# A change to a kernel

A Trainium2 kernel in Tile. Each change is traced through the code before it is run; then its result is given, and at the end why.

## The inputs

From the reference program:

~~~python
D_MODEL = 1024
BATCH = 1
SEQ = 512
DEPTH = 1
DEC_BATCH = 1
DEC_SEQ = 1024
PAST_LEN = 128
GRID_W = 64
HEAD_DIM = 64
A_HEADS = 8
A_KV_HEADS = 2
A_GROUP = A_HEADS // A_KV_HEADS
B_HEADS = 8
NA_ROWS_MAX = 8
NA_COLS = 16
Q_BLOCK = 128
D_FF = 4 * D_MODEL
ROPE_THETA = 10000.0
ALPHA = (2 * DEPTH) ** 0.25
BETA = (8 * DEPTH) ** -0.25
EPS = 1e-6
A_Q = A_HEADS * HEAD_DIM
A_KV = A_KV_HEADS * HEAD_DIM
B_W = B_HEADS * HEAD_DIM
N_IN = A_Q + 2 * A_KV + 3 * B_W + 2 * D_MODEL
SPLIT_POINTS = [A_Q, A_Q + A_KV, A_Q + 2 * A_KV, A_Q + 2 * A_KV + B_W,
                A_Q + 2 * A_KV + 2 * B_W, A_Q + 2 * A_KV + 3 * B_W,
                A_Q + 2 * A_KV + 3 * B_W + D_MODEL]
RPB_R = 2 * NA_ROWS_MAX - 1
RPB_C = 2 * NA_COLS - 1
kernel_name = "hybrid_gqa_natten_deepnorm_encoder"
_drawn_inputs = setup_inputs
def setup_inputs(seed: int = 0) -> dict:
    key = jax.random.key(seed)
    ks = jax.random.split(key, 20)
    f32 = jnp.float32
    nrm = lambda k, shape, s: jax.random.normal(k, shape, f32) * s
    return {
        "x_prompt": nrm(ks[0], (BATCH, SEQ, D_MODEL), 1.0),
        "x_sample": nrm(ks[1], (DEC_BATCH, DEC_SEQ, D_MODEL), 1.0),
        "c_prompt": nrm(ks[2], (BATCH, D_MODEL), 1.0),
        "c_sample": nrm(ks[3], (DEC_BATCH, D_MODEL), 1.0),
        "w_ada": nrm(ks[4], (DEPTH, D_MODEL, 6 * D_MODEL), 0.5 * D_MODEL ** -0.5),
        "b_ada": nrm(ks[5], (DEPTH, 6 * D_MODEL), 0.02),
        "w_in": nrm(ks[6], (DEPTH, D_MODEL, N_IN), D_MODEL ** -0.5),
        "q_norm_a": 1.0 + nrm(ks[7], (DEPTH, HEAD_DIM), 0.05),
        "k_norm_a": 1.0 + nrm(ks[8], (DEPTH, HEAD_DIM), 0.05),
        "rpb_b": nrm(ks[9], (DEPTH, B_HEADS, RPB_R, RPB_C), 0.1),
        "w_out_a": nrm(ks[10], (DEPTH, A_Q, D_MODEL), A_Q ** -0.5),
        "w_out_b": nrm(ks[11], (DEPTH, B_W, D_MODEL), B_W ** -0.5),
        "w_out": nrm(ks[12], (DEPTH, D_MODEL, D_MODEL), BETA * D_MODEL ** -0.5),
        "ln_mix_g": 1.0 + nrm(ks[13], (DEPTH, D_MODEL), 0.05),
        "ln_mix_b": nrm(ks[14], (DEPTH, D_MODEL), 0.02),
        "w_ff1": nrm(ks[15], (DEPTH, D_MODEL, D_FF), D_MODEL ** -0.5),
        "w_ff2": nrm(ks[16], (DEPTH, D_FF, D_MODEL), BETA * D_FF ** -0.5),
        "ln_ff_g": 1.0 + nrm(ks[17], (DEPTH, D_MODEL), 0.05),
        "ln_ff_b": nrm(ks[18], (DEPTH, D_MODEL), 0.02),
    }
def setup_inputs(seed=0):
    import zlib
    import numpy as np
    out = dict(_drawn_inputs(seed))
    spreads = {}
    factors = {'q_norm_a': 8.0, 'k_norm_a': 8.0, 'rpb_b': 8.0, 'ln_mix_b': 2.807, 'ln_ff_b': 2.909}
    for name, (base, spread) in spreads.items():
        noise = np.random.default_rng([zlib.crc32(name.encode()), seed]).standard_normal(out[name].shape)
        drawn = base * np.exp(spread * noise) if base else spread * noise
        out[name] = __import__('jax').numpy.asarray(drawn.astype(out[name].dtype))
    for name, factor in factors.items():
        out[name] = (out[name] * factor).astype(out[name].dtype)
    return out
~~~

## The kernel

This version passes the check below. Parts that the changes do not touch are left out, as marked.

~~~python
# ... lines 1 to 4 stand in the diff
from concourse import mybir
from concourse.masks import make_identity
from concourse._compat import with_exitstack
F32 = mybir.dt.float32
F32R = mybir.dt.float32r
BF16 = mybir.dt.bfloat16
AF = mybir.ActivationFunctionType
ALU = mybir.AluOpType
AX = mybir.AxisListType
P = 128
D = 1024
KT = D // P
CH = 512
TT = CH // P
GW = 64
HD = 64
FF = 4096
ALPHA = 2.0 ** 0.25
EPS = 1e-6
KC0 = (0, 8, 24, 32)
RPB_W = 1009
# ... lines 26 to 35 stand in the diff
        self.ctx, self.tc, self.nc, self.a = ctx, tc, tc.nc, a
    @staticmethod
    def weave(*gens):
        live = [[0.0, i, g] for i, g in enumerate(gens)]
        while live:
            e = min(live)
            try:
# ... lines 43 to 48 stand in the diff
        def rest():
            yield first
            yield from g
        return rest()
    @staticmethod
    def chain(*parts):
        total, done = float(sum(w for _, w in parts)), 0.0
        for g, w in parts:
            for x in g:
                yield (done + w * x) / total
            done += w
    def pool(self, name, side="left", bufs=1, **kw):
        st = ExitStack()
        p = st.enter_context(self.tc.tile_pool(name=name, bufs=bufs, side=side, reuse_waits="tile", **kw))
        return p, st
    def wunit(self, src, pool=None, tag="", bufs=4, gain=None, raws=None, engine=None):
# ... lines 65 to 68 left out
            raw = self.W.tile([P, D], F32, tag="wraw", name="wraw", bufs=3)
# ... lines 70 to 72 left out
        hi = (pool or self.W).tile([P, D], F32R, tag="whi" + tag, name="whi", bufs=bufs)
        lo = (pool or self.W).tile([P, D], F32R, tag="wlo" + tag, name="wlo", bufs=bufs)
        nc.scalar.activation(hi, raw, AF.Copy)
        (engine or nc.vector).tensor_tensor(lo, raw, hi, op=ALU.subtract)
        return hi, lo
    def stream(self, srcs, ahead=AHEAD, **kw):
        srcs, units = list(srcs), []
        for i in range(len(srcs)):
            while len(units) < min(i + 1 + ahead, len(srcs)):
                units.append(self.wunit(srcs[len(units)], **kw))
            yield units[i]
    def load_twice(self, dst, src):
        for h in range(2):
            self.nc.sync.dma_start(dst[h * 64:(h + 1) * 64].bitcast(F32), src)
    def mm3(self, out, l, r, start, stop):
        mm = self.nc.tensor.matmul
# ... lines 89 to 96 stand in the diff
    def rstd_steps(self, pool, out, var, scale, n):
        nc = self.nc
        ve = pool.tile([P, n], F32, tag="rs_v", name="rs_v", bufs=4)
        t = pool.tile([P, n], F32, tag="rs_t", name="rs_t", bufs=4)
        nc.vector.tensor_scalar(ve, var, scale, EPS, op0=ALU.mult, op1=ALU.add)
# ... lines 102 to 121 left out
            yield
    def ln_stats(self, pool, xts, tag):
        out = []
# ... lines 125 to 142 stand in the diff
        self.ctx.enter_context(_)
        C = self.C
        self.W, W_st = self.pool("wts")
        self.ctx.enter_context(W_st)
        self.dr = self.ctx.enter_context(tc.tile_pool(name="dr", bufs=1, space=bass.MemoryType.DRAM))
        self.ident = C.tile([P, P], F32, name="ident")
        make_identity(nc, self.ident)
# ... lines 150 to 178 left out
        ahead = sums(0)
# ... lines 180 to 206 left out
    def mod_rest(self, n0, n1):
        for nt in range(n0, n1):
            w = self.W.tile([P, D], F32, tag="wraw", name="wraw", bufs=3)
            self.nc.sync.dma_start(w, self.a["wada"][nt - 16])
            self.mod_column(nt, w, self.cpool)
            yield (nt + 1.0 - n0) / (n1 - n0)
# ... lines 213 to 229 left out
    def u_load(self, ch, pool, t):
        seq, t0 = ch
        xt = pool.tile([P, D], F32, tag="xt", name="xt", bufs=8)
        self.nc.sync.dma_start(xt, self.x[seq][t0 + t * P:t0 + (t + 1) * P, :])
        return xt
    def u_norm(self, xts, pool):
        ln = []
        for _ in self.ln_steps(pool, xts, "u", ln):
            yield
        mv, rs = ln
# ... lines 240 to 253 stand in the diff
        for j in range(nu):
            hi, lo = next(ws)
            hv = hi.rearrange("p (k n) -> p k n", n=n)
            lv = lo.rearrange("p (k n) -> p k n", n=n)
            for t in range(TT):
# ... lines 259 to 267 stand in the diff
        for c, U in enumerate(Us):
            for k in range(KT):
                self.mm3(ps[c], (hi[:, k * P:(k + 1) * P], lo[:, k * P:(k + 1) * P]), U[k], k == 0, k == KT - 1)
        return ps
    def stack(self, pool, src, dsts, scale=None, perm=False):
        nc = self.nc
        for j in range(2):
            t = pool.tile([P, CH], F32R, tag="stk", name="stk", bufs=3)
            a, b = (slice(0, 64), slice(64, 128)) if j == 0 else (slice(64, 128), slice(0, 64))
            s = src[a]
            if perm:
                s = s.rearrange("p (r b c) -> p b r c", b=4, c=16)
                v = t.rearrange("p (b r c) -> p b r c", b=4, c=16)
            else:
                v = t
            nc.scalar.activation(v[a], s, AF.Copy, scale=1.0 if scale is None else scale)
            if scale is None:
                nc.vector.tensor_tensor(v[b], s, v[a], op=ALU.subtract)
            else:
                nc.vector.scalar_tensor_tensor(v[b], s, scale, v[a], op0=ALU.mult, op1=ALU.subtract)
            nc.sync.dma_start(dsts[j], t.bitcast(F32))
    def rope_norm(self, pool, rq, rk):
        nc = self.nc
        rs, steps = [], []
        for xs, nh in ((rq, 8), (rk, 2)):
# ... lines 293 to 296 left out
                q = pool.tile([P, 512], F32, tag="rt", name="rt", bufs=2)[:, :nh * HD]
# ... lines 298 to 312 left out
        t2 = pool.tile([P, 512], F32, tag="rt", name="rt", bufs=2)[:, :n]
        cb = cg.unsqueeze(1).broadcast_to([P, nh, HD])
        sb = sg.unsqueeze(1).broadcast_to([P, nh, HD]).rearrange("p h (i two) -> p h i two", two=2)
# ... lines 316 to 322 left out
    def rope_tables(self, pool, t0):
# ... lines 324 to 328 left out
        for nm in ("q_norm", "k_norm"):
# ... lines 330 to 336 left out
            t = pool.tile([P, 2, TT, HD], F32, tag="t" + nm, name="rtab", bufs=1)
            for j in range(2):
                nc.gpsimd.tensor_tensor(t[:, j], cs[:, j], g[:, j].unsqueeze(1).broadcast_to([P, TT, HD]), op=ALU.mult)
# ... lines 340 to 349 stand in the diff
        sl = slice(t0, t0 + CH)
        s = self.scr[seq]
        ws = self.stream([a["wq"][i] for i in range(4)] + [a["wkv"][i] for i in range(2)]
                         + [a["wst"][i] for i in range(8)] + [a["wvb"][i] for i in range(4)])
# ... lines 354 to 362 stand in the diff
            nc.scalar.activation(r, ps[t], AF.Copy)
            rq.append(r)
        rk = []
# ... lines 366 to 374 stand in the diff
            rk.append(r)
            vh = pool.tile([P, 2, 2, HD], F32R, tag="vhl", name="vhl", bufs=2)
            pv = ps[t][:, 128:256].rearrange("p (k d) -> p k d", d=HD)
            nc.scalar.activation(vh[:, :, 0, :], pv, AF.Copy)
            nc.vector.tensor_tensor(vh[:, :, 1, :], pv, vh[:, :, 0, :], op=ALU.subtract)
            r = t0 + t * P
# ... lines 381 to 383 left out
        def q_rope(t):
            q2.append(self.rope(pool, rq[t], 8, rs[0][:, t * 8:t * 8 + 8], tq[:, 0, t], tq[:, 1, t]))
        def k_rope(t):
            k2.append(self.rope(pool, rk[t], 2, rs[1][:, t * 2:t * 2 + 2], tk[:, 0, t], tk[:, 1, t]))
        def q_stack(hp):
            self.pair_stack(pool, q2, hp, [s["qa"][2 * hp + j][:, sl] for j in range(2)])
        def k_stack(_):
            self.pair_stack(pool, k2, 0, [s["ka"][j][:, sl] for j in range(2)])
        todo = {2: [(q_rope, 0)], 3: [(q_rope, 1), (k_rope, 0)], 4: [(q_rope, 2), (k_rope, 1)],
# ... lines 393 to 399 stand in the diff
                self.stack(pool, ps, [s["kb"][2 * (i - 4) + j][:, sl] for j in range(2)], scale=0.125)
            if i == 2:
                rs = next(norm)
            for f, x in todo.get(i, ()):
                f(x)
# ... lines 405 to 415 stand in the diff
            r = t0 // GW + 2 * t
            for hp in range(4):
                for i in range(2):
                    c0 = (r % 4 + i) * GW
                    nc.sync.dma_start(s["vb"][hp][c0:c0 + GW, r // 4], v[i * GW:(i + 1) * GW, hp * P:(hp + 1) * P])
# ... lines 421 to 431 stand in the diff
        T = self.T[seq]
        s = self.scr[seq]
# ... lines 434 to 444 stand in the diff
                V = pool.tile([P, nk, P], F32R, tag="V", name="V", bufs=2)
                nc.sync.dma_start(V.bitcast(F32), s["va"][:, kv * P:(kv + 1) * P].rearrange("(k p) d -> p k d", p=P))
                KV[kv] = (K, V)
            if h not in Qs:
# ... lines 449 to 519 stand in the diff
        s = self.scr[seq]
        rows = T // GW
        nrt = rows // 8
        KR = 12 if nrt > 1 else 8
        ng, NK = KR // 4, KR * 32
        mask = pool.tile([P, nrt * 4, NK], BF16, name="mask")
        nc.gpsimd.dma_start(mask, a["mask%d" % seq])
        heads, vals = {}, {}
        def load(h):
            if h in heads:
                return heads[h]
            if h % 2 == 0:
                V = pool.tile([P, 4, rows // 4, P], F32, tag="V", name="V", bufs=2)
                src = s["vb"][h // 2]
                for i in range(4):
                    vr = V[i * 32:(i + 1) * 32]
                    for b in range(4):
                        c0 = i * GW + KC0[b]
                        nc.sync.dma_start(vr[:, b], src[c0:c0 + 32])
                vals[h // 2] = V
            Q = pool.tile([P, T], F32R, tag="Q", name="Q", bufs=2)
            nc.sync.dma_start(Q.bitcast(F32), s["qb"][h])
            K = []
            for r in range(2):
                k = pool.tile([P, T], F32R, tag=f"K{r}", name="K", bufs=2)
                o = 64 * (r if h % 2 == 0 else 1 - r)
                self.load_twice(k, s["kb"][h][o:o + 64, :])
                K.append(k.rearrange("p (r c) -> p r c", c=GW))
            heads[h] = (Q, K)
            return heads[h]
        def load_bias(h):
            W = pool.tile([P, RPB_W], F32, tag="Wb", name="Wb", bufs=3)
# ... lines 552 to 555 left out
        def bias(h, rt, b):
            W = tables[h]
            ro = 4 * rt - 8 * rt + 7
            f0 = 1471 - 64 * (ro + 4) - (KC0[b] - 16 * b + 15) - 16
            wm = pool.tile([P, NK], F32, tag="wm", name="wm", bufs=4)
            wv = bass.AP(tensor=W.tensor, offset=W.offset + f0, ap=[list(W.ap[0]), [-64, KR], [-1, 32]])
# ... lines 562 to 630 stand in the diff
        nc.vector.scalar_tensor_tensor(x, x, rs, b, op0=ALU.mult, op1=ALU.add)
    def out_merge(self, ch, pool, M):
        nc, a = self.nc, self.a
        seq, t0 = ch
        sl = slice(t0, t0 + CH)
        s = self.scr[seq]
        O = []
        for nm in ("oa", "ob"):
            for k in range(4):
                raw = self.W.tile([P, CH], F32, tag="wraw", name="wraw", bufs=3)
                nc.sync.dma_start(raw, s[nm][k * P:(k + 1) * P, sl])
                oh = pool.tile([P, CH], F32R, tag="oh", name="oh", bufs=8)
                ol = pool.tile([P, CH], F32R, tag="ol", name="ol", bufs=8)
                nc.scalar.activation(oh, raw, AF.Copy)
                nc.vector.tensor_tensor(ol, raw, oh, op=ALU.subtract)
                O.append((oh, ol))
        ws = self.primed(self.stream(a["wab"][n] for n in range(KT)))
        yield 0.0
        for n, (hi, lo) in enumerate(ws):
            ts = []
            for j in range(2):
# ... lines 652 to 658 stand in the diff
                    nc.scalar.activation(g, g, AF.Sigmoid)
                nc.vector.tensor_tensor(g, ps, g, op=ALU.mult)
                ts.append(g)
            nc.gpsimd.tensor_tensor(ts[0], ts[0], ts[1], op=ALU.add)
            mh = pool.tile([P, CH], F32R, tag="mh", name="mh", bufs=8)
            ml = pool.tile([P, CH], F32R, tag="ml", name="ml", bufs=8)
            nc.scalar.activation(mh, ts[0], AF.Copy)
            nc.vector.tensor_tensor(ml, ts[0], mh, op=ALU.subtract)
            M.append((mh, ml))
            yield (n + 1.0) / KT
    def out_mix(self, ch, M, R, pool, cst):
        nc, a = self.nc, self.a
        seq, t0 = ch
        g1 = cst.tile([P, D], F32, tag="g1", name="g1")
        nc.sync.dma_start(g1, self.grow[seq, 0].partition_broadcast(P))
        ws = self.primed(self.stream(a["wo"][i] for i in range(8)))
        yield
        R.extend(pool.tile([P, D], F32, tag="r", name="r", bufs=4) for _ in range(TT))
# ... lines 677 to 695 left out
        seq, t0 = ch
        s = self.scr[seq]
        sl = slice(t0, t0 + CH)
        ln = []
        for i, _ in enumerate(self.ln_steps(pool, R, "o", ln)):
# ... lines 701 to 707 left out
        for i, _ in enumerate(self.ln_steps(pool, R, "p", ln)):
# ... lines 709 to 713 left out
        for kt in range(KT):
# ... lines 715 to 718 left out
        seq, t0 = ch
        U = []
        for k in range(KT):
            raw = self.W.tile([P, CH], F32, tag="wraw", name="wraw", bufs=3)
            nc.sync.dma_start(raw, self.scr[seq]["u2"][k][:, t0:t0 + CH])
            uh = upool.tile([P, CH], F32R, tag="uh" + tag, name="uh", bufs=8)
            ul = upool.tile([P, CH], F32R, tag="ul" + tag, name="ul", bufs=8)
# ... lines 726 to 729 left out
    def ff(self, chs, Us, ws, pool, ypool, cst):
        nc, a = self.nc, self.a
        G = 4
        Y = None
        ng = FF // P // G
        steps, done = float(ng * (G + 1) * len(chs)), 0
# ... lines 736 to 743 left out
                        x1 = self.W.tile([P, D], F32, tag="wraw", name="wraw", bufs=3)
# ... lines 745 to 805 left out
        seq, t0 = ch
# ... lines 807 to 818 left out
    def scratch(self):
        self.scr = []
        for q in range(2):
            T = self.T[q]
            t = lambda nm, sh: self.dr.tile(sh, F32, name=f"{nm}{q}")
            self.scr.append(dict(
                qa=[t(f"qa{h}_", [P, T]) for h in range(8)], ka=[t(f"ka{h}_", [P, T]) for h in range(2)],
                va=t("va_", [T, 2 * P]), qb=[t(f"qb{h}_", [P, T]) for h in range(8)],
                kb=[t(f"kb{h}_", [P, T]) for h in range(8)], vb=[t(f"vb{h}_", [256, T // 256, P]) for h in range(4)],
                g=[t(f"g{i}_", [P, T]) for i in range(16)], oa=t("oa_", [512, T]), ob=t("ob_", [512, T]),
                x1=t("x1_", [T, D]), u2=[t(f"u2{i}_", [P, T]) for i in range(KT)]))
    def run(self):
# ... lines 831 to 833 left out
        self.T = (512, 1024)
        self.setup()
        self.scratch()
        pc = (0, 0)
        scs = [(1, 0), (1, 512)]
        def psum(name, **kw):
# ... lines 840 to 845 stand in the diff
                base = 0.0 if name == "g" else GQ[seq]
                for x in f(seq, tmp, psp):
# ... lines 848 to 854 stand in the diff
        xp, xS_st = self.pool("xt")
        tmp, st = self.pool("pPt")
# ... lines 857 to 863 stand in the diff
            next(first)
            if b >= 3 and b % 2:
                next(proj)
        self.weave(first)
        mp_st.close()
        def lead():
# ... lines 870 to 872 left out
            for i, _ in enumerate(self.u_norm(XS[0], xp)):
                yield 0.8 + 0.02 * i
        def sample_u():
            norm = self.u_norm(XS[1], xp)
            for kt in range(KT):
# ... lines 878 to 923 stand in the diff
        cst, cst_st = self.pool("oc")
        self.lnmg = cst.tile([P, D], F32, name="lnmg")
        self.lnmb = cst.tile([P, D], F32, name="lnmb")
        nc.sync.dma_start(self.lnmg, a["lnmg"].partition_broadcast(P))
        nc.sync.dma_start(self.lnmb, a["lnmb"].partition_broadcast(P))
        chs = [pc] + scs
        R = []
        mix = self.out_mix(pc, M, R, tmp, cst)
        next(mix)
        for i, c in enumerate(chs):
# ... lines 934 to 940 stand in the diff
            if ahead:
                mix = self.out_mix(chs[i + 1], M, R, tmp, cst)
                def merge():
                    for x in ahead:
# ... lines 945 to 951 left out
        hp, h_st = self.pool("fh", side="right")
        yp, y_st = self.pool("fy", side="right")
        late = {}
# ... lines 955 to 957 left out
        ws = self.stream(w1 + w1 + w1[-4:], pool=wp, tag="1", bufs=2, ahead=1)
# ... lines 959 to 967 left out
        US = [self.ff_load(scs[0], late["u"], "s"), self.ff_load(scs[1], upF, "p")]
# ... lines 969 to 983 left out
    nrt = rows // 8
    KR = 12 if nrt > 1 else 8
    m = np.full((P, nrt * 4, KR, 32), NEG, np.float32)
    for rt in range(nrt):
# ... lines 988 to 1039 left out
    got = r.results[0]
    return (got["out_y_prompt"][None], got["out_y_sample"][None])
~~~

## The check

Each version is built for the chip and then run in the instruction-level simulator with its race detector on. The run must end, and the outputs must be finite and agree with the reference within bounds. A version can fail by a data race, a semaphore race, a deadlock, NaN or inf, wrong values, a read of memory that it has not written, or a refusal by the build. The simulator fills memory that was never written with NaN and refuses most reads of bytes that still belong to an earlier tile. Tile gives a tile its slot at its first write; tiles of one tag take their slots in the order in which the code first writes them, while other ready work may be reordered; a deadlock over slots is found when the kernel is built. The race detector takes semaphore waits and drains, with what follows from them, as order. Queue order serves between TensorE's matmuls and transposes, except in the row-tile case below; on another engine it does not order a compute instruction's write after an earlier compute instruction's read, whatever the distance. It also counts as data races, when nothing orders them, two engines on one PSUM bank and 32-partition quadrant, reads included; two matmuls from different row tiles of one tiling mode into one bank and quadrant; and two Pool instructions in which different Q7 cores both read or both write the same 16 partitions, the cores being counted from each operand's start partition. A wait on an engine's compute instruction covers its earlier compute instructions. Most reads of SBUF or PSUM bytes last written under another tensor's name are refused, padding included.

## Change 1, to the kernel above

~~~diff
--- before.py
+++ after.py
@@ -1,4 +1,5 @@
 from contextlib import ExitStack
+from functools import partial
 import numpy as np
 import concourse.bass as bass
 import concourse.tile as tile
@@ -26,10 +27,11 @@
 NM = 26
 MK = 3
 LN = 0.35
-GL = 0.06
 AHEAD = 1
-GQ = (0.55, 0.55)
-AT = (1.1, 0.94)
+GQ = (0.55, 0.58)
+AT = (1.02, 0.96)
+LEAD = 0.04
+GAP = 8
 NEG = -1e30
 class Kern:
     def __init__(self, ctx, tc, a):
@@ -43,6 +45,18 @@
                 e[0] = next(e[2]) or 0.0
             except StopIteration:
                 live.remove(e)
+    @staticmethod
+    def share(g, total):
+        for i, _ in enumerate(g):
+            yield (i + 1.0) / total
+    @staticmethod
+    def coarse(g):
+        for x in g:
+            if x is not None:
+                yield x
+    def in_order(self, *gens):
+        with self.tc.manual_schedule(engines={mybir.EngineType.PE}):
+            self.weave(*gens)
     @staticmethod
     def primed(g):
         first = next(g)
@@ -89,8 +103,19 @@
         mm(out, l[0], r[0], start=start, stop=False)
         mm(out, l[0], r[1], start=False, stop=False)
         mm(out, l[1], r[0], start=False, stop=stop)
+    def mm3s(self, out, l, r, start, stop):
+        mm = self.nc.tensor.matmul
+        for i, (x, y) in enumerate(((l[0], r[0]), (l[0], r[1]), (l[1], r[0]))):
+            mm(out, x, y, start=start and i == 0, stop=stop and i == 2)
+            if self.small:
+                self.small.pop(0)()
+            yield
+    def drain(self):
+        while self.small:
+            self.small.pop(0)()
     def dps(self):
-        return self.psD.tile([P, CH], F32, tag="D", name="D")
+        self.nd += 1
+        return self.psD[self.nd % len(self.psD)].tile([P, CH], F32, tag="D", name="D")
     def rstd(self, pool, out, var, scale, n):
         for _ in self.rstd_steps(pool, out, var, scale, n):
             pass
@@ -125,18 +150,24 @@
         for _ in self.ln_steps(pool, xts, tag, out, len(xts)):
             pass
         return out
-    def mod_tile(self, pool, xns, s, sh0, sc0, kt, vector=False):
+    def mod_tile(self, *args, **kw):
+        for x in self.mod_steps(*args, **kw):
+            pass
+        return x
+    def mod_steps(self, pool, xns, s, sh0, sc0, kt, vector=False):
         nc = self.nc
         ps = self.dps()
         for t in range(TT):
             nc.tensor.transpose(ps[:, t * P:(t + 1) * P], xns[t][:, kt * P:(kt + 1) * P], self.ident)
+            if t < TT - 1:
+                yield
         u = pool.tile([P, CH], F32, tag="uf", name="uf", bufs=3)
         sc, sh = (self.modc[:, s, c + kt:c + kt + 1] for c in (sc0, sh0))
         if vector:
             nc.vector.tensor_scalar(u, ps, sc, sh, op0=ALU.mult, op1=ALU.add)
         else:
             nc.scalar.activation(u, ps, AF.Identity, scale=sc, bias=sh)
-        return u
+        yield u
     def setup(self):
         nc, tc, a = self.nc, self.tc, self.a
         self.C, _ = self.pool("const")
@@ -240,14 +271,20 @@
         for t in range(TT):
             self.nc.vector.tensor_scalar(xts[t], xts[t], mv[:, t, 0:1], rs[:, t:t + 1], op0=ALU.subtract, op1=ALU.mult)
             yield
-    def u_tile(self, seq, xns, pool, upool, U, kt):
-        nc = self.nc
-        u = self.mod_tile(pool, xns, seq, 0, 8, kt, seq == 0)
+    def u_tile(self, *args):
+        for _ in self.u_steps(*args):
+            pass
+    def u_steps(self, seq, xns, pool, upool, U, kt):
+        nc = self.nc
+        for u in self.mod_steps(pool, xns, seq, 0, 8, kt, seq == 0):
+            if u is None:
+                yield
         uh = upool.tile([P, CH], F32R, tag="uh", name="uh")
         ul = upool.tile([P, CH], F32R, tag="ul", name="ul")
         nc.scalar.activation(uh, u, AF.Copy)
         nc.vector.tensor_tensor(ul, u, uh, op=ALU.subtract)
         U.append((uh, ul))
+        yield
     def tokmajor(self, U, ws, kper, n, ps):
         ps.extend(self.dps() for _ in range(TT))
         nu = KT // kper
@@ -259,9 +296,15 @@
                 for i in range(kper):
                     k = j * kper + i
                     uh, ul = U[k]
-                    self.mm3(ps[t][:, :n], (uh[:, t * P:(t + 1) * P], ul[:, t * P:(t + 1) * P]),
-                             (hv[:, i, :], lv[:, i, :]), k == 0, k == KT - 1)
-            yield
+                    yield from self.mm3s(ps[t][:, :n], (uh[:, t * P:(t + 1) * P], ul[:, t * P:(t + 1) * P]),
+                                         (hv[:, i, :], lv[:, i, :]), k == 0, k == KT - 1)
+            yield j
+    def wstats(self, hi_lo, U, out):
+        hi, lo = hi_lo
+        ps = self.dps()
+        for k in range(KT):
+            yield from self.mm3s(ps, (hi[:, k * P:(k + 1) * P], lo[:, k * P:(k + 1) * P]), U[k], k == 0, k == KT - 1)
+        out.append(ps)
     def wstat(self, hi_lo, Us):
         hi, lo = hi_lo
         ps = [self.dps() for _ in Us]
@@ -340,10 +383,14 @@
             out.append(t)
         return out
     def pair_stack(self, pool, q2s, hp, dsts):
-        ps = self.dps()
-        for t in range(TT):
-            self.nc.tensor.transpose(ps[:, t * P:(t + 1) * P], q2s[t][:, hp * P:(hp + 1) * P], self.ident)
-        self.stack(pool, ps, dsts)
+        got = []
+        def turn(t):
+            if t == 0:
+                got.append(self.dps())
+            self.nc.tensor.transpose(got[0][:, t * P:(t + 1) * P], q2s[t][:, hp * P:(hp + 1) * P], self.ident)
+            if t == TT - 1:
+                self.stack(pool, got[0], dsts)
+        self.small.extend(partial(turn, t) for t in range(TT))
     def proj(self, ch, U, pool):
         nc, a = self.nc, self.a
         seq, t0 = ch
@@ -354,9 +401,9 @@
         tq, tk = self.rope_tables(pool, t0)
         done = 0
         ps = []
-        for _ in self.tokmajor(U, ws, 2, 512, ps):
-            done += 1
-            yield done / 18.0
+        for x in self.tokmajor(U, ws, 2, 512, ps):
+            done += x is not None
+            yield x if x is None else done / 18.0
         rq = []
         for t in range(TT):
             r = pool.tile([P, 512], F32, tag="rq", name="rq", bufs=4)
@@ -366,9 +413,9 @@
         norm = self.rope_norm(pool, rq, rk)
         next(norm)
         ps = []
-        for _ in self.tokmajor(U, ws, 4, 256, ps):
-            done += 1
-            yield done / 18.0
+        for x in self.tokmajor(U, ws, 4, 256, ps):
+            done += x is not None
+            yield x if x is None else done / 18.0
         for t in range(TT):
             r = pool.tile([P, P], F32, tag="rk", name="rk", bufs=4)
             nc.scalar.activation(r, ps[t][:, 0:128], AF.Copy)
@@ -393,7 +440,9 @@
                 5: [(q_rope, 3), (k_rope, 2)], 6: [(k_rope, 3)],
                 7: [(q_stack, 0)], 8: [(q_stack, 1)], 9: [(q_stack, 2)], 10: [(q_stack, 3)], 11: [(k_stack, 0)]}
         for i in range(8):
-            ps = self.wstat(next(ws), [U])[0]
+            ps = []
+            yield from self.wstats(next(ws), U, ps)
+            ps = ps[0]
             if i < 4:
                 self.stack(pool, ps, [s["qb"][2 * i + j][:, sl] for j in range(2)], perm=True)
             else:
@@ -405,11 +454,15 @@
             done += 1
             yield done / 18.0
         ps = []
-        for j, _ in enumerate(self.tokmajor(U, ws, 2, 512, ps)):
+        for j in self.tokmajor(U, ws, 2, 512, ps):
+            if j is None:
+                yield
+                continue
             for f, x in todo.get(8 + j, ()):
                 f(x)
             done += 1
             yield done / 18.0
+        self.drain()
         for t in range(TT):
             v = pool.tile([P, CH], F32, tag="vb", name="vb", bufs=2)
             nc.scalar.activation(v, ps[t], AF.Copy)
@@ -421,11 +474,14 @@
     def gates(self, chs, Us, pool, func):
         nc, a = self.nc, self.a
         for i, w in enumerate(self.stream(a["wst"][8 + i] for i in range(16))):
-            ps = self.wstat(w, Us)
-            for (seq, t0), p in zip(chs, ps):
+            for (seq, t0), U in zip(chs, Us):
+                ps = []
+                yield from self.wstats(w, U, ps)
                 g = pool.tile([P, CH], F32, tag="gst", name="gst", bufs=2)
-                nc.scalar.activation(g, p, func)
+                nc.scalar.activation(g, ps[0], func)
                 nc.sync.dma_start(self.scr[seq]["g"][i][:, t0:t0 + CH], g)
+                for _ in range(GAP if len(self.psD) == 1 else 0):
+                    yield
             yield (i + 1) / 16.0
     def gqa(self, seq, pool, psp):
         nc = self.nc
@@ -434,11 +490,12 @@
         nh, nk = T // CH, T // P
         blocks = [(kv, h, qc) for kv in range(2) for h in range(4 * kv, 4 * kv + 4) for qc in range(nh)]
         KV, Qs = {}, {}
+        LAG, DEPTH = (1, 2) if nh > 1 else (0, 1)
         def load(kv, h):
             if kv is not None and kv not in KV:
                 K = []
                 for r in range(2):
-                    k = pool.tile([P, T], F32R, tag=f"K{r}", name="K", bufs=1)
+                    k = pool.tile([P, T], F32R, tag=f"K{r}", name="K", bufs=2)
                     o = 64 * (r if kv == 0 else 1 - r)
                     self.load_twice(k, s["ka"][kv][o:o + 64, :])
                     K.append(k)
@@ -449,71 +506,105 @@
                 Q = pool.tile([P, T], F32R, tag="Q", name="Q", bufs=2)
                 nc.sync.dma_start(Q.bitcast(F32), s["qa"][h])
                 Qs[h] = Q
-            return KV[kv][0] if kv is not None else None, Qs[h]
-        def softmax(blk, qt):
+        def scores(blk, qt):
             kv, h, qc = blk
-            K, Q = load(kv, h)
-            S = psp.tile([P, T], F32, tag="S", name="S", bufs=2 if nh == 1 else 1)
+            K, Q = KV[kv][0], Qs[h]
+            got = []
             q = Q[:, qc * CH + qt * P:qc * CH + (qt + 1) * P]
-            for k in range(nh):
-                for r in range(2):
-                    nc.tensor.matmul(S[:, k * CH:(k + 1) * CH], q, K[r][:, k * CH:(k + 1) * CH],
-                                     start=r == 0, stop=r == 1)
-            m = pool.tile([P, 1], F32, tag="m", name="m", bufs=4)
-            nc.vector.tensor_reduce(m, S[:, :T], axis=AX.X, op=ALU.max, negate=True)
-            p = pool.tile([P, T], F32, tag="P", name="P", bufs=8 if nh > 1 else 7)
-            z = pool.tile([P, 1], F32, tag="z", name="z", bufs=4)
-            nc.scalar.activation(p, S[:, :T], AF.Exp, bias=m, scale=1.0, accum_out=z)
-            nc.vector.reciprocal(z, z)
-            if qt % 2:
-                nc.vector.tensor_scalar(p, p, z, None, op0=ALU.mult)
-            else:
-                nc.scalar.activation(p, p, AF.Copy, scale=z)
-            return p
-        def values(blk, Ps, acc, k):
+            def product(k, r):
+                if not got:
+                    got.append(psp.tile([P, T], F32, tag="S", name="S", bufs=2))
+                nc.tensor.matmul(got[0][:, k * CH:(k + 1) * CH], q, K[r][:, k * CH:(k + 1) * CH],
+                                 start=r == 0, stop=r == 1)
+            def softmax():
+                S = got[0]
+                m = pool.tile([P, 1], F32, tag="m", name="m", bufs=4)
+                nc.vector.tensor_reduce(m, S[:, :T], axis=AX.X, op=ALU.max, negate=True)
+                p = pool.tile([P, T], F32, tag="P", name="P", bufs=8 + LAG)
+                z = pool.tile([P, 1], F32, tag="z", name="z", bufs=4)
+                nc.scalar.activation(p, S[:, :T], AF.Exp, bias=m, scale=1.0, accum_out=z)
+                nc.vector.reciprocal(z, z)
+                if qt % 2:
+                    nc.vector.tensor_scalar(p, p, z, None, op0=ALU.mult)
+                else:
+                    nc.scalar.activation(p, p, AF.Copy, scale=z)
+                Ps[blk].append(p)
+            return [partial(product, k, r) for k in range(nh) for r in range(2)], softmax
+        def turns(blk, k):
+            got = []
+            def turn(qt):
+                if not got:
+                    got.append(psp.tile([P, CH], F32, tag="T", name="T", bufs=1 if nh == 1 else 2))
+                nc.tensor.transpose(got[0][:, qt * P:(qt + 1) * P], Ps[blk][qt][:, k * P:(k + 1) * P], self.ident)
+            def split():
+                tp = got[0]
+                ph = pool.tile([P, CH], F32R, tag="ph", name="ph", bufs=2 + DEPTH)
+                pl = pool.tile([P, CH], F32R, tag="pl", name="pl", bufs=2 + DEPTH)
+                nc.scalar.activation(ph, tp, AF.Copy)
+                nc.vector.tensor_tensor(pl, tp, ph, op=ALU.subtract)
+                pend.append((blk, k, ph, pl))
+            return [partial(turn, qt) for qt in range(TT)], split
+        def products():
+            blk, k, ph, pl = pend.pop(0)
             V = KV[blk[0]][1]
-            tp = psp.tile([P, CH], F32, tag="T", name="T", bufs=1 if nh == 1 else 2)
-            for qt in range(TT):
-                nc.tensor.transpose(tp[:, qt * P:(qt + 1) * P], Ps[qt][:, k * P:(k + 1) * P], self.ident)
-            ph = pool.tile([P, CH], F32R, tag="ph", name="ph", bufs=3)
-            pl = pool.tile([P, CH], F32R, tag="pl", name="pl", bufs=3)
-            nc.scalar.activation(ph, tp, AF.Copy)
-            nc.vector.tensor_tensor(pl, tp, ph, op=ALU.subtract)
-            flush()
-            pend.append((acc, V, k, ph, pl))
-        pend = []
-        def flush():
-            if pend:
-                acc, V, k, ph, pl = pend.pop()
-                nc.tensor.matmul(acc, V[:, k, :], ph, start=k == 0, stop=False)
-                nc.tensor.matmul(acc, V[:, k, :], pl, start=False, stop=k == nk - 1)
-        def finish(blk, acc):
-            flush()
+            def product(i, p):
+                if k == 0 and i == 0:
+                    acc[blk] = psp.tile([P, CH], F32, tag="A", name="A", bufs=1)
+                nc.tensor.matmul(acc[blk], V[:, k, :], p, start=k == 0 and i == 0, stop=k == nk - 1 and i == 1)
+            return [partial(product, 0, ph), partial(product, 1, pl)], (blk if k == nk - 1 else None)
+        def finish(blk):
             kv, h, qc = blk
+            a = acc.pop(blk)
             t = pool.tile([64, CH], F32, tag="ot", name="ot", bufs=1)
-            nc.scalar.activation(t, acc[64:128], AF.Copy)
+            nc.scalar.activation(t, a[64:128], AF.Copy)
             o = pool.tile([64, CH], F32, tag="o", name="o", bufs=2)
-            nc.vector.tensor_tensor(o, acc[0:64], t, op=ALU.add)
+            nc.vector.tensor_tensor(o, a[0:64], t, op=ALU.add)
             nc.sync.dma_start(s["oa"][h * 64:(h + 1) * 64, qc * CH:(qc + 1) * CH], o)
+        Ps, acc, pend = {b: [] for b in blocks}, {}, []
         load(*blocks[0][:2])
-        yield GL
-        prev = None
-        n = float(len(blocks) + 1)
-        for i, blk in enumerate(blocks + [None]):
-            acc = psp.tile([P, CH], F32, tag="A", name="A", bufs=1) if prev else None
-            Ps = []
-            for qt in range(TT):
-                if blk:
-                    Ps.append(softmax(blk, qt))
-                    if qt == 1 and i + nh < len(blocks):
-                        load(None, blocks[i + nh][1])
-                if prev:
-                    for k in range(qt * nk // TT, (qt + 1) * nk // TT):
-                        values(prev[0], prev[1], acc, k)
-                yield (i + (qt + 1) / TT) / n
-            if prev:
-                finish(prev[0], acc)
-            prev = (blk, Ps) if blk else None
+        yield LEAD
+        kq = nk // TT
+        first = [(b, qt) for b in blocks for qt in range(TT)]
+        second = [None] * (TT + LAG) + [(b, k) for b in blocks for k in range(nk)]
+        second[:TT + LAG] = [None] * (kq * (TT + LAG))
+        steps = len(second) // kq + 1
+        for i in range(steps):
+            bigs, softmax = [], None
+            if i < len(first):
+                blk, qt = first[i]
+                if qt == 1:
+                    n = i // TT
+                    if n + 1 < len(blocks):
+                        load(blocks[n + 1][0], blocks[n + 1][1])
+                    if n + nh < len(blocks):
+                        load(None, blocks[n + nh][1])
+                bigs, softmax = scores(blk, qt)
+            for j in range(kq):
+                small, split = [], None
+                if kq * i + j < len(second) and second[kq * i + j]:
+                    small, split = turns(*second[kq * i + j])
+                big, end = bigs[j * 2:j * 2 + 2], None
+                if pend and (len(pend) >= DEPTH or not small):
+                    b, end = products()
+                    big = big + b
+                for n in range(max(len(small), len(big))):
+                    for x in (small, big):
+                        if n < len(x):
+                            x[n]()
+                    yield LEAD + (1.0 - LEAD) * (i + (j + (n + 1.0) / TT) / kq) / (steps + 1)
+                if split:
+                    split()
+                if end:
+                    finish(end)
+            if softmax:
+                softmax()
+        while pend:
+            big, end = products()
+            for x in big:
+                x()
+                yield 1.0
+            if end:
+                finish(end)
     def na(self, seq, pool, psp):
         nc, a = self.nc, self.a
         T = self.T[seq]
@@ -562,69 +653,82 @@
             nc.gpsimd.tensor_tensor(wm.rearrange("p (r c) -> p r c", c=32), wv,
                                     mask[:, rt * 4 + b, :].rearrange("p (r c) -> p r c", c=32), op=ALU.add)
             biases[h, rt, b] = wm
-        def softmax(h, rt, b):
+        def scores(h, rt, b):
             Q, K = load(h)
             kr0 = 4 * rt
             wm = biases.pop((h, rt, b))
-            S = psp.tile([P, NK], F32, tag="S", name="S", bufs=2)
+            got = []
             q = Q[:, rt * CH + b * P:rt * CH + (b + 1) * P]
-            for r in range(2):
-                nc.tensor.matmul(S, q, K[r][:, kr0:kr0 + KR, KC0[b]:KC0[b] + 32], start=r == 0, stop=r == 1)
-            sb = pool.tile([P, NK], F32, tag="sb", name="sb", bufs=2)
-            m = pool.tile([P, 1], F32, tag="m", name="m", bufs=4)
-            nc.vector.tensor_tensor_reduce(sb, S, wm, 1.0, -3e38, ALU.add, ALU.max, accum_out=m)
-            nc.vector.tensor_scalar(m, m, -1.0, None, op0=ALU.mult)
-            p = pool.tile([P, NK], F32, tag="P", name="P", bufs=3)
-            z = pool.tile([P, 1], F32, tag="z", name="z", bufs=4)
-            nc.scalar.activation(p, sb, AF.Exp, bias=m, scale=1.0, accum_out=z)
-            nc.vector.reciprocal(z, z)
-            nc.vector.tensor_scalar(p, p, z, None, op0=ALU.mult)
-            return p
-        def values(h, rt, b, p, acc):
-            V = vals[h // 2]
-            tp = psp.tile([P, NK], F32, tag="T", name="T", bufs=2 if nrt > 1 else 1)
-            for g in range(ng):
-                nc.tensor.transpose(tp[:, g * P:(g + 1) * P], p[:, g * P:(g + 1) * P], self.ident)
-            pt = pool.tile([P, NK], F32, tag="pt", name="pt", bufs=2)
-            nc.scalar.activation(pt, tp, AF.Copy)
-            return lambda: weigh(h, rt, b, V, pt, acc)
-        def weigh(h, rt, b, V, pt, acc):
-            for g in range(ng):
-                nc.tensor.matmul(acc[0:64, b * P:(b + 1) * P], V[:, b, rt + g, (h % 2) * 64:(h % 2) * 64 + 64],
-                                 pt[:, g * P:(g + 1) * P], start=g == 0, stop=g == ng - 1)
+            def product(r):
+                if not got:
+                    got.append(psp.tile([P, NK], F32, tag="S", name="S", bufs=2))
+                nc.tensor.matmul(got[0], q, K[r][:, kr0:kr0 + KR, KC0[b]:KC0[b] + 32], start=r == 0, stop=r == 1)
+            def softmax():
+                sb = pool.tile([P, NK], F32, tag="sb", name="sb", bufs=2)
+                m = pool.tile([P, 1], F32, tag="m", name="m", bufs=4)
+                nc.vector.tensor_tensor_reduce(sb, got[0], wm, 1.0, -3e38, ALU.add, ALU.max, accum_out=m)
+                nc.vector.tensor_scalar(m, m, -1.0, None, op0=ALU.mult)
+                p = pool.tile([P, NK], F32, tag="P", name="P", bufs=4)
+                z = pool.tile([P, 1], F32, tag="z", name="z", bufs=4)
+                nc.scalar.activation(p, sb, AF.Exp, bias=m, scale=1.0, accum_out=z)
+                nc.vector.reciprocal(z, z)
+                nc.vector.tensor_scalar(p, p, z, None, op0=ALU.mult)
+                return p
+            return [partial(product, r) for r in range(2)], softmax
+        def turns(p):
+            got = []
+            def turn(g):
+                if not got:
+                    got.append(psp.tile([P, NK], F32, tag="T", name="T", bufs=2 if nrt > 1 else 1))
+                nc.tensor.transpose(got[0][:, g * P:(g + 1) * P], p[:, g * P:(g + 1) * P], self.ident)
+            def copy():
+                pt = pool.tile([P, NK], F32, tag="pt", name="pt", bufs=3)
+                nc.scalar.activation(pt, got[0], AF.Copy)
+                return pt
+            return [partial(turn, g) for g in range(ng)], copy
+        def weigh(h, rt, b, pt, g):
+            if b == 0 and g == 0:
+                acc[h, rt] = psp.tile([P, CH], F32, tag="A", name="A", bufs=1)
+            nc.tensor.matmul(acc[h, rt][0:64, b * P:(b + 1) * P],
+                             vals[h // 2][:, b, rt + g, (h % 2) * 64:(h % 2) * 64 + 64],
+                             pt[:, g * P:(g + 1) * P], start=g == 0, stop=g == ng - 1)
         def finish(h, rt, acc):
             o = pool.tile([64, CH], F32, tag="o", name="o", bufs=2)
             nc.vector.tensor_copy(o.rearrange("p (r b c) -> p b r c", b=4, c=16),
                                   acc[0:64].rearrange("p (b r c) -> p b r c", b=4, c=16))
             nc.sync.dma_start(s["ob"][h * 64:(h + 1) * 64, rt * CH:(rt + 1) * CH], o)
         items = [(h, rt, b) for h in range(8) for rt in range(nrt) for b in range(4)]
-        acc, pend, late = None, [], None
+        acc, ps, pts = {}, [], []
         load_bias(0)
         load(0)
         load_bias(1)
         for it in items[:3]:
             bias(*it)
-        for i, it in enumerate(items + [None, None]):
-            if i + 3 < len(items):
+        yield LEAD
+        n = len(items)
+        for i in range(n + 3):
+            if i + 3 < n:
                 bias(*items[i + 3])
-            if i + 4 * nrt < len(items) and i % (4 * nrt) == 0:
+            if i + 4 * nrt < n and i % (4 * nrt) == 0:
                 load(items[i + 4 * nrt][0])
-            if i + 8 * nrt < len(items) and i % (4 * nrt) == 0:
+            if i + 8 * nrt < n and i % (4 * nrt) == 0:
                 load_bias(items[i + 8 * nrt][0])
-            if it:
-                pend.append((it, softmax(*it)))
-            nxt = None
-            if pend and (len(pend) > 1 or not it):
-                blk, p = pend.pop(0)
-                if blk[2] == 0:
-                    acc = psp.tile([P, CH], F32, tag="A", name="A", bufs=1)
-                nxt = (blk, acc, values(*blk, p, acc))
-            if late:
-                late[2]()
-                if late[0][2] == 3:
-                    finish(late[0][0], late[0][1], late[1])
-            late = nxt
-            yield (i + 1.0) / (len(items) + 2)
+            big, softmax = scores(*items[i]) if i < n else ([], None)
+            small, copy = turns(ps.pop(0)) if 2 <= i < n + 2 else ([], None)
+            if i >= 3:
+                it, pt = items[i - 3], pts.pop(0)
+                big = big + [partial(weigh, *it, pt, g) for g in range(ng)]
+            for j in range(max(len(big), len(small))):
+                for x in (big, small):
+                    if j < len(x):
+                        x[j]()
+                if softmax and j == 1:
+                    ps.append(softmax())
+                if copy and j == ng - 1:
+                    pts.append(copy())
+                yield LEAD + (1.0 - LEAD) * (i + (j + 1.0) / (2 + ng)) / (n + 3)
+            if i >= 3 and it[2] == 3:
+                finish(it[0], it[1], acc.pop(it[:2]))
     def affine(self, x, mu, rs, g, b):
         nc = self.nc
         nc.vector.scalar_tensor_tensor(x, x, mu, g, op0=ALU.subtract, op1=ALU.mult)
@@ -652,7 +756,8 @@
                 ps = self.dps()
                 for k in range(4):
                     kk = 4 * j + k
-                    self.mm3(ps, (hi[:, kk * P:(kk + 1) * P], lo[:, kk * P:(kk + 1) * P]), O[kk], k == 0, k == 3)
+                    yield from self.mm3s(ps, (hi[:, kk * P:(kk + 1) * P], lo[:, kk * P:(kk + 1) * P]), O[kk],
+                                         k == 0, k == 3)
                 g = pool.tile([P, CH], F32, tag="og", name="og", bufs=4)
                 nc.sync.dma_start(g, s["g"][8 * j + n][:, sl])
                 if seq:
@@ -840,6 +945,7 @@
             st = ExitStack()
             return st.enter_context(tc.tile_pool(name=name, space=bass.MemoryType.PSUM, reuse_waits="tile", **kw)), st
         def attention(seq):
+            more = None
             for name, f, w in (("g", self.gqa, GQ[seq]), ("n", self.na, 1.0 - GQ[seq])):
                 tmp, st = self.pool(name + str(seq))
                 psp, pst = psum("ps" + name + str(seq), bufs=1)
@@ -848,7 +954,14 @@
                     yield AT[seq] * (base + w * x)
                 pst.close()
                 st.close()
-        self.psD, psD_st = psum("psD", bufs=8)
+                if seq and name == "g":
+                    p, more = psum("psDn", bufs=2)
+                    self.psD = self.psD + [p, p]
+            if more:
+                self.psD = self.psD[:1]
+                more.close()
+        p, psD_st = psum("psD", bufs=8)
+        self.psD, self.nd, self.small = [p], 0, []
         upP, uP_st = self.pool("uP", bufs=8)
         UP = []
         self.mod_pool()
@@ -857,7 +970,7 @@
         mp, mp_st = self.pool("mod", side="right")
         XP, XS = [self.u_load(pc, xp, t) for t in range(TT)], [[], []]
         first = self.mod_first(mp, XP, upP, UP)
-        proj = self.proj(pc, UP, tmp)
+        proj = self.coarse(self.proj(pc, UP, tmp))
         next(first)
         self.weave(self.u_norm(XP, xp))
         for b in range(KT):
@@ -878,46 +991,49 @@
                 if kt < TT:
                     XS[1].append(self.u_load(scs[1], xp, kt))
                 next(norm)
-                self.u_tile(1, XS[0], tmp, upS, US[0], kt)
-                yield 0.0625 * (kt + 1)
+                yield from self.u_steps(1, XS[0], tmp, upS, US[0], kt)
             for kt in range(KT):
-                self.u_tile(1, XS[1], tmp, upS, US[1], kt)
-                yield 0.5 + 0.0625 * (kt + 1)
+                yield from self.u_steps(1, XS[1], tmp, upS, US[1], kt)
         self.weave(proj, self.mod_rest(16, NM), lead())
         st.close()
         upS, uS_st = self.pool("uS", side="right", bufs=16)
         US = [[], []]
         tmp, st = self.pool("uSt", side="right")
         tmg, stg = self.pool("gaP")
-        self.weave(sample_u(), self.gates([pc], [UP], tmg, AF.Sigmoid), self.mod_rest(NM, 48))
+        self.in_order(self.share(sample_u(), 64), self.share(self.gates([pc], [UP], tmg, AF.Sigmoid), 400),
+                      self.mod_rest(NM, 48))
         stg.close()
         xS_st.close()
         self.csb_st.close()
         uP_st.close()
         st.close()
         psD_st.close()
-        self.psD, psD_st = psum("psD4", bufs=4)
+        p, psD_st = psum("psD4", bufs=4)
+        self.psD = [p]
         tmp, st = self.pool("pSt", side="right")
         def finish():
             yield 0.2
             self.mod_finish(tmp)
-        self.weave(attention(0), self.chain(*[(self.proj(c, U, tmp), 1) for c, U in zip(scs, US)]), finish())
+        both = self.chain(*[(self.share(self.proj(c, U, tmp), 488), 1) for c, U in zip(scs, US)])
+        self.in_order(attention(0), both, finish())
         st.close()
         psD_st.close()
-        self.psD, psD_st = psum("psD3", bufs=3)
+        p, psD_st = psum("psD1", bufs=1)
+        self.psD = [p]
         tmp, st = self.pool("gaS", side="right")
         M, om = [], {}
         def fill():
-            for x in self.gates(scs, US, tmp, AF.Copy):
+            for x in self.share(self.gates(scs, US, tmp, AF.Copy), 768 + 16):
                 yield 0.8 * x
             st.close()
             uS_st.close()
             om["pool"], om["st"] = self.pool("om", side="right")
-            for x in self.out_merge(pc, om["pool"], M):
+            for x in self.share(self.out_merge(pc, om["pool"], M), 200):
                 yield 0.8 + 0.2 * x
-        self.weave(attention(1), fill())
+        self.in_order(attention(1), fill())
         psD_st.close()
-        self.psD, psD_st = psum("psD8", bufs=8)
+        p, psD_st = psum("psD8", bufs=8)
+        self.psD = [p]
         upF, uF_st = self.pool("uF")
         wp, w_st = self.pool("fw")
         tmp, st = self.pool("or")
@@ -934,7 +1050,7 @@
             M, ahead = [], None
             for k, _ in enumerate(mix):
                 if k == MK and i + 1 < len(chs):
-                    ahead = self.out_merge(chs[i + 1], om["pool"], M)
+                    ahead = self.coarse(self.out_merge(chs[i + 1], om["pool"], M))
                     next(ahead)
             norm = self.out_norm(c, R, tmp)
             R = []
~~~

### Trace

1. The diff, hunk by hunk.
- Constants and import: `GL` goes; `GQ` and `AT` change; `LEAD` and `GAP` arrive; `partial` is imported.
- `share`, `coarse`, `in_order`: generator helpers; `in_order` puts a weave under `tc.manual_schedule(engines={mybir.EngineType.PE})`.
- `mm3s`, `drain`, `dps`: per-matmul yields; a queue `self.small` of TensorE closures popped after each matmul; `dps` rotates over a list of PSUM pools, tag `D`.
- `mod_steps`, `u_steps`, `tokmajor`, `wstats`: stepped forms, tag `D`.
- `pair_stack`: its four transposes go into `self.small`; its `D` tile is made in the first closure.
- `proj`, `gates`: adapted to the stepped forms; `proj` calls `drain` near its end.
- `gqa`, `na`: rewritten pipelines, PSUM tags `S`, `T`, `A`; SBUF tags `K`, `P`, `ph`, `pl`, `pt` change depth.
- `out_merge`: uses `mm3s`.
- `run`: pool `psDn` is added between the two sample attentions; `psD3` becomes `psD1`; three weaves become `in_order`.

2. PSUM space, in 2 KiB banks of 8. Phase `psD4`: 4 for `D`; gqa on the prompt has `S` [128,512] x2, `T` x1, `A` x1, so 4; total 8. Its na: `S` [128,256] x2, `T`, `A`, padded to a bank each, 4; total 8. Phase `psD1`: 1 for `D`; gqa on the sample has `S` [128,1024] = 2 banks x2 = 4, `T` 2, `A` 1; total 8. Then `psDn` 2 plus na `S` 2, `T` 2, `A` 1 and `psD1` 1; total 8. All fit exactly, and none has a spare bank.

3. gqa on the prompt, `LAG, DEPTH = 0, 1`, `nk=4`, `kq=1`. `second` begins with 4 `None`, so step 4 has scores of block 1, tile 0, and turns of block 0, k=0. `turns(blk, 0)` reads `Ps[blk][0..3]`, appended by `softmax()` at steps 0 to 3. Step 5 pops `products` for k=0. Live `P` tiles: block 0's four are used through step 7, while block 1's four are made at steps 4 to 7; `bufs=8` suffices. `T` with one slot: `split` reads it before the next turn's write. `A` with one slot: block 0's k=3 product runs at step 8 and `finish` follows; block 1's k=0 product is at step 9. No cycle.

4. gqa on the sample, `LAG=1`, `kq=2`, `nk=8`. `second` has 10 `None`, so block 0's k=0 comes at step 5, when tile index 4 (block 1, qt 0) already exists. Its last, k=7, is at step 8, where `P` number 9 is allocated only after that step's turns, since `softmax()` ends the step. At most 9 are live, and `bufs=8 + LAG` is 9. `pend` holds up to `DEPTH=2` plus the one being split; `bufs=4` covers it.

5. na on the sample: `n=64`, `ng=3`. Scores at i, turns of item i-2, weigh of item i-3. `ps.append(softmax())` at j=1 precedes the same trip's later steps, while `ps.pop(0)` at trip 2 takes item 0. At most three `P` tiles are live, bufs 4. `A`: the last weigh of b=3 and its `finish` come before the next b=0. No cycle.

6. `psDn` closes inside `attention(1)`. Is a `D` tile in use then? The last na yield is 0.96*(0.58+0.42*(0.04+0.96*66.6/67)), about 0.9577. `fill` passes that at 158 of 200 merge steps: 1 for the initial yield, then 6*25+7, so n=6 has 7 of its 24 matmuls done. A tile may therefore straddle `more.close()`. No pool reopens there before `psD8`, after the weave. Whether the builder objects to use after the close is not shown; the step stays open and does not carry the verdict.

7. The `D` tag under `psD4`, with `self.in_order(attention(0), both, finish())`. `p, psD_st = psum("psD4", bufs=4)` and `self.psD = [p]`, so every `dps()` draws on one tag with four slots. In `proj` the last product is `self.tokmajor(U, ws, 2, 512, ps)`, with `ps.extend(self.dps() for _ in range(TT))`: four tiles. With `kper=2`, `nu = KT // kper = 4`, and the loop runs j outside, t inside. Each tile gets k=0,1 at j=0 and k=6,7 at j=3. So all four tiles are live from j=0 until `nc.scalar.activation(v, ps[t], AF.Copy)` after the loop.

8. What else draws a `D` tile meanwhile? `todo` has `7: [(q_stack, 0)], 8: [(q_stack, 1)], 9: [(q_stack, 2)], 10: [(q_stack, 3)], 11: [(k_stack, 0)]`. `q_stack(0)` is queued after i=7, before the tokmajor loop.
 - j=0, t=0: matmul 1 writes tile t0 (slot 1); `self.small.pop(0)()` runs turn 0, writing Q0 (slot 2). Turns 1 to 3 follow matmuls 2 to 4 and `stack` reads Q0.
 - t1 and t2 take slots 3 and 4. t3 waits for the reads of Q0 by ScalarE and VectorE, which depend on nothing later on TensorE. It takes slot 2.
 - After j=0 the loop body runs `todo.get(8 + 0)`, so four closures for `q_stack(1)` enter `self.small`.
 - j=1, t=0: the first matmul adds to t0. Then `mm3s` pops turn 0, whose `got.append(self.dps())` makes a fifth tile, and its transpose is that tile's first write.

9. Can that fifth tile get a slot? Slots 1 to 4 hold t0, t3, t1, t2. Each is released only after its `activation(v, ps[t])`, which needs the k=7 matmuls of j=3. Those TensorE instructions come later in the traced order than this transpose. The older code made the same five requests, so why did it pass? There TensorE work was not pinned: the transposes could be put off, and the remaining tokmajor matmuls issued first. `in_order` pins exactly that engine with `manual_schedule(engines={PE})`, which by its name and use keeps the traced order. The transpose waits for a slot; the matmuls that would free one stand behind it. The cycle closes inside TensorE's own order, whatever the other engines do.

10. Could anything break the cycle? `drain` runs only after the loop. The attention weave uses its own PSUM pools. `dps` rotates over `self.psD`, which here has length 1. The first `proj`, for the prompt, has `psD` with eight slots and a plain `weave`, so five tiles fit there. The first `in_order`, with `sample_u` and `gates`, also has eight slots and holds few. The single slot of `psD1` is fed by `wstats` and `out_merge` one tile at a time, with the reader before the next first write, and `self.small` is empty by then. Only the sample projections meet the fault, and the first of them does.

11. Weighing. The space sums fit, and the attention pipelines close on their slot counts. The pool closed around a live tile is doubtful but comes later in the program. The fifth `D` tile against four slots, on a fixed TensorE order, is certain on every schedule that honours that order, and a deadlock over slots is found when the kernel is built. The forecast is a deadlock at the `q_stack(1)` transposes inside the last `tokmajor` of the first sample projection.

Verdict before the run: it deadlocks (chance of passing: 10 in 100).

### Result

The version deadlocked.

~~~text
DeadlockException: Deadlock detected!
Tile D_3991 (needed by I-3992, InstMatmult from kernel.py::390) is waiting for a slot of tag 'D' (without tag= or offset=, a tile's tag is its name) of pool 'psD4' (bufs=4); all of that tag's slots are held by D_3910, D_3911, D_3912, D_3913.
Tile whi_4303 (needed by I-4305, InstActivation from kernel.py::89) is waiting for a slot of tag 'whi' (without tag= or offset=, a tile's tag is its name) of pool 'wts' (bufs=4); all of that tag's slots are held by whi_3916, whi_3986, whi_4077, whi_4297.
Tile wraw_4460 (needed by I-4461, InstDMACopy from kernel.py::84) is waiting for a slot of tag 'wraw' (without tag= or offset=, a tile's tag is its name) of pool 'wts' (bufs=3); all of that tag's slots are held by wraw_4301, wraw_4343, wraw_4430.
If the tiles on a line above must be live at the same time, raise bufs= for their tag or give some of them another tag.
  line 1153, in kernel: with tile.TileContext(nc) as tc:
~~~

## Trying a fix

Step 9 found it: D_3910 to D_3913 are the last tokmajor's four tiles, and D_3991 is the q_stack(1) tile that transpose I-3992 needs. The whi and wraw lines queue behind that stop. The repair tried here keeps stacks out of trips j=1 to 3, still interleaved with matmuls.

~~~diff
--- before.py
+++ after.py
@@ -438,6 +438,7 @@
             self.pair_stack(pool, k2, 0, [s["ka"][j][:, sl] for j in range(2)])
         todo = {2: [(q_rope, 0)], 3: [(q_rope, 1), (k_rope, 0)], 4: [(q_rope, 2), (k_rope, 1)],
-                5: [(q_rope, 3), (k_rope, 2)], 6: [(k_rope, 3)],
-                7: [(q_stack, 0)], 8: [(q_stack, 1)], 9: [(q_stack, 2)], 10: [(q_stack, 3)], 11: [(k_stack, 0)]}
+                5: [(q_rope, 3), (k_rope, 2)],
+                6: [(k_rope, 3), (q_stack, 0), (q_stack, 1), (q_stack, 2), (q_stack, 3)],
+                7: [(k_stack, 0)]}
         for i in range(8):
             ps = []
~~~

Sixteen closures of the q stacks now pop during the 24 matmuls of i=7, where one product tile is live. The four of k_stack pop in trip j=0 before t1 is written, as q_stack(0) did. No fifth live D tile remains, and the ropes are traced before their stacks. The main risk is a second fault that was hidden: psDn may close around a live merge tile, as step 6 left open. Chance of passing: 62 in 100.

The patched version passed the check.

The run confirms the cause and cure: the check passes, though the patched version was not run on a chip. No fifth `D` tile now meets the four accumulators. The patch gives up only the spread: four stacks share the matmuls of i=7, and trips j=1 to 3 have none between theirs. The pass shows no objection to closing `psDn`, but not whether the straddling tile lay in that pool.

## Why change 1 failed

The rule, from the message and the code: with TensorE order fixed, a first write by TensorE may not need a slot that only later TensorE work can free. Before the change `proj` asked for the same tiles, but without `manual_schedule`, so the matmuls that finish the accumulators could go ahead of a waiting transpose. Pinning the order took that freedom away, and the stacks have to fit the four slots as traced.

On a chip. The build stops while the instructions are being ordered, so no program exists and nothing reaches a chip.

The trace in hindsight. Steps 7 to 9 decided it, and they hold: four live accumulators, one more tile requested at the first matmul of j=1, and a fixed TensorE order.

Step 9 rested on a reading of `manual_schedule` "by its name and use"; the deadlock supports it. Step 6 left open a `D` tile straddling `more.close()`. The patched version keeps those lines and the same number of `dps()` calls, and it passes, so the check does not object there. Steps 2 to 5 are likewise supported by that pass, since the patch leaves their lines alone.

To carry over. When a change pins TensorE to code order and defers transposes into a queue popped between matmuls, count the PSUM tiles of the shared tag live at each pop that first writes a new tile: accumulators that only later matmuls can finish must leave a slot free there.
